# Move the Strassen weight sums of the down projection from GpSimd to VectorE, with three quads per trip and new slab-reuse waits

A Trainium2 kernel in raw Bass, reviewed for correctness before it was run.

## The reference

~~~python
import jax, jax.numpy as jnp
from jax import lax
import numpy as np
D_MODEL = 2048
BATCH = 1
SEQ = 256
DEPTH = 1
CONF_WIDTH = D_MODEL // 2
CONF_KERNEL = 31
SCONV_WIDTH = D_MODEL // 2
SCONV_KERNEL = 3
HEAD_DIM = 64
N_Q_HEADS = (D_MODEL // 2) // HEAD_DIM
N_KV_HEADS = 4
Q_WIDTH = N_Q_HEADS * HEAD_DIM
KV_WIDTH = N_KV_HEADS * HEAD_DIM
WINDOW = 128
BLOCK = 128
N_BRANCH = 3
D_FF = 4 * D_MODEL
RMS_EPS = 1e-6
LN_EPS = 1e-5
IN_SPLITS = (CONF_WIDTH, CONF_WIDTH,
             SCONV_WIDTH, SCONV_WIDTH, SCONV_WIDTH,
             Q_WIDTH, KV_WIDTH, KV_WIDTH,
             N_BRANCH * D_MODEL)
IN_WIDTH = sum(IN_SPLITS)
kernel_name = "hybrid_conformer_shortconv_swa_sink_block"
def rmsnorm(x, g):
    xf = x.astype(jnp.float32)
    y = xf * lax.rsqrt(jnp.mean(xf * xf, axis=-1, keepdims=True) + RMS_EPS)
    return y.astype(x.dtype) * g
def layernorm(x, g, b):
    xf = x.astype(jnp.float32)
    mu = jnp.mean(xf, axis=-1, keepdims=True)
    var = jnp.mean(jnp.square(xf - mu), axis=-1, keepdims=True)
    y = (xf - mu) * lax.rsqrt(var + LN_EPS)
    return y.astype(x.dtype) * g + b
def causal_depthwise_conv(x, w):
    k, c = w.shape
    return lax.conv_general_dilated(
        x, w[:, None, :].astype(x.dtype), window_strides=(1,),
        padding=((k - 1, 0),), dimension_numbers=("NWC", "WIO", "NWC"),
        feature_group_count=c)
def split_columns(u):
    outs, start = [], 0
    for width in IN_SPLITS:
        outs.append(u[..., start:start + width])
        start += width
    return outs
def sliding_window_sink_attention(q, k, v, sinks):
    b, s, _ = q.shape
    nb = s // BLOCK
    grp = N_Q_HEADS // N_KV_HEADS
    qb = q.reshape(b, nb, BLOCK, N_KV_HEADS, grp, HEAD_DIM)
    def band(t):
        t = t.reshape(b, s, N_KV_HEADS, HEAD_DIM)
        prev = jnp.pad(t, ((0, 0), (BLOCK, 0), (0, 0), (0, 0)))[:, :s]
        prev = prev.reshape(b, nb, BLOCK, N_KV_HEADS, HEAD_DIM)
        cur = t.reshape(b, nb, BLOCK, N_KV_HEADS, HEAD_DIM)
        return jnp.concatenate([prev, cur], axis=2)
    kb, vb = band(k), band(v)
    scores = jnp.einsum("bnqhgd,bnkhd->bnhgqk", qb, kb,
                        preferred_element_type=jnp.float32) * (HEAD_DIM ** -0.5)
    blk = jnp.arange(nb)
    qpos = blk[:, None, None] * BLOCK + jnp.arange(BLOCK)[None, :, None]
    kpos = (blk[:, None, None] - 1) * BLOCK + jnp.arange(2 * BLOCK)[None, None, :]
    diff = qpos - kpos
    valid = (diff >= 0) & (diff < WINDOW) & (kpos >= 0)
    scores = jnp.where(valid[None, :, None, None], scores, -jnp.inf)
    sink = sinks.astype(jnp.float32).reshape(1, 1, N_KV_HEADS, grp, 1, 1)
    m = jnp.maximum(jnp.max(scores, axis=-1, keepdims=True), sink)
    p = jnp.exp(scores - m)
    denom = jnp.sum(p, axis=-1, keepdims=True) + jnp.exp(sink - m)
    probs = (p / denom).astype(v.dtype)
    out = jnp.einsum("bnhgqk,bnkhd->bnqhgd", probs, vb)
    return out.reshape(b, s, Q_WIDTH)
def setup_inputs(seed: int = 0) -> dict:
    key = jax.random.key(seed)
    ks = jax.random.split(key, 20)
    f32 = jnp.float32
    def nrm(k, shape, scale):
        return jax.random.normal(k, shape, f32) * scale
    return {
        "x": nrm(ks[0], (BATCH, SEQ, D_MODEL), 1.0),
        "norm_mix_g": 1.0 + nrm(ks[1], (DEPTH, D_MODEL), 0.02),
        "w_in": nrm(ks[2], (DEPTH, D_MODEL, IN_WIDTH), D_MODEL ** -0.5),
        "gate_b": nrm(ks[3], (DEPTH, N_BRANCH, D_MODEL), 0.02),
        "conf_dw": nrm(ks[4], (DEPTH, CONF_KERNEL, CONF_WIDTH), CONF_KERNEL ** -0.5),
        "conf_ln_g": 1.0 + nrm(ks[5], (DEPTH, CONF_WIDTH), 0.02),
        "conf_ln_b": nrm(ks[6], (DEPTH, CONF_WIDTH), 0.02),
        "w_conf_out": nrm(ks[7], (DEPTH, CONF_WIDTH, D_MODEL), CONF_WIDTH ** -0.5),
        "sconv_w": nrm(ks[8], (DEPTH, SCONV_KERNEL, SCONV_WIDTH), SCONV_KERNEL ** -0.5),
        "w_sconv_out": nrm(ks[9], (DEPTH, SCONV_WIDTH, D_MODEL), SCONV_WIDTH ** -0.5),
        "sinks": nrm(ks[10], (DEPTH, N_Q_HEADS), 0.5),
        "w_attn_out": nrm(ks[11], (DEPTH, Q_WIDTH, D_MODEL), Q_WIDTH ** -0.5),
        "w_mix_out": nrm(ks[12], (DEPTH, D_MODEL, D_MODEL), D_MODEL ** -0.5),
        "norm_ffn_g": 1.0 + nrm(ks[13], (DEPTH, D_MODEL), 0.02),
        "w_up": nrm(ks[14], (DEPTH, D_MODEL, D_FF), D_MODEL ** -0.5),
        "w_down": nrm(ks[15], (DEPTH, D_FF, D_MODEL), D_FF ** -0.5),
        "final_g": 1.0 + nrm(ks[16], (D_MODEL,), 0.02),
    }
def reference(x, norm_mix_g, w_in, gate_b, conf_dw, conf_ln_g, conf_ln_b, w_conf_out,
              sconv_w, w_sconv_out, sinks, w_attn_out, w_mix_out, norm_ffn_g,
              w_up, w_down, final_g):
    b, s, d = x.shape
    for l in range(DEPTH):
        h = rmsnorm(x, norm_mix_g[l])
        u = h @ w_in[l]
        a_val, a_gate, b_gate, c_gate, b_h, q, k, v, g = split_columns(u)
        a = a_val * jax.nn.sigmoid(a_gate)
        a = causal_depthwise_conv(a, conf_dw[l])
        a = jax.nn.silu(layernorm(a, conf_ln_g[l], conf_ln_b[l]))
        y_a = a @ w_conf_out[l]
        sc = causal_depthwise_conv(c_gate * b_h, sconv_w[l])
        y_b = (b_gate * sc) @ w_sconv_out[l]
        y_c = sliding_window_sink_attention(q, k, v, sinks[l]) @ w_attn_out[l]
        gates = jax.nn.sigmoid(g.reshape(b, s, N_BRANCH, d) + gate_b[l])
        merged = gates[:, :, 0] * y_a + gates[:, :, 1] * y_b + gates[:, :, 2] * y_c
        x = x + merged @ w_mix_out[l]
        h = rmsnorm(x, norm_ffn_g[l])
        x = x + jnp.square(jax.nn.relu(h @ w_up[l])) @ w_down[l]
    return rmsnorm(x, final_g)
_drawn_inputs = setup_inputs
def setup_inputs(seed=0):
    import zlib
    import numpy as np
    out = dict(_drawn_inputs(seed))
    spreads = {}
    factors = {'norm_mix_g': 2.852,
     'gate_b': 8.0,
     'conf_ln_g': 60.392,
     'conf_ln_b': 64.0,
     'sinks': 64.0,
     'norm_ffn_g': 11.644,
     'final_g': 8.469}
    for name, (base, spread) in spreads.items():
        noise = np.random.default_rng([zlib.crc32(name.encode()), seed]).standard_normal(out[name].shape)
        drawn = base * np.exp(spread * noise) if base else spread * noise
        out[name] = __import__('jax').numpy.asarray(drawn.astype(out[name].dtype))
    for name, factor in factors.items():
        out[name] = (out[name] * factor).astype(out[name].dtype)
    return out
~~~

## The kernel before

This version passed the check below.

Parts that the change does not touch are left out, as marked.

~~~python
import concourse.bass as bass
from concourse import mybir
from contextlib import ExitStack
F32 = mybir.dt.float32
F32R = mybir.dt.float32r
ACT = mybir.ActivationFunctionType
ALU = mybir.AluOpType
AX = mybir.AxisListType
P = 128
D = 2048
SEQ = 256
FF = 4 * D
NT = D // P
W2 = D // 2
HT = W2 // P
TAPS = 31
TAPS3 = 3
HD = 64
HEADS = W2 // HD
KVH = 4
KVW = KVH * HD
BLK = 128
SC = 3 * BLK
MASKED = -3.0e38
RMS_EPS = 1e-6
LN_EPS = 1e-5
COLS = 256
KT = 4
ROWS = KT * P
RING = 4
LOOKAHEAD = 3
KFULL = D // ROWS
DCOLS = 512
DKT = KT * COLS // DCOLS
DROWS = DKT * P
KDOWN = D // DROWS
NBLK = D // DCOLS
C_AVAL, C_AGATE = 0, W2
C_B, C_C, C_BH = 2 * W2, 3 * W2, 4 * W2
C_Q, C_K, C_V = 5 * W2, 6 * W2, 6 * W2 + KVW
C_G = 6 * W2 + 2 * KVW
PR_G2, PR_G1 = 0, 80
PR_LNG, PR_LNB, PR_W3, PR_DW = 128, 136, 144, 256
PR_A, PR_B = 16, 40
class Phase:
    def __init__(self, name, trips, groups, slab0, group0):
        self.name, self.trips, self.slab0, self.group0 = name, trips, slab0, group0
        self.slabs = []
# ... lines 49 to 51 left out
        self.nslabs = len(self.slabs)
        assert self.nslabs % RING == 0
def plan():
    rows = [("glu", 4, [KFULL] * 2), ("short", 4, [KFULL] * 3), ("kv", 1, [KFULL] * 2),
            ("q", 2, [KFULL] * 2),
            ("B", NBLK, [KDOWN, KDOWN // 2]), ("C", NBLK, [KDOWN, KDOWN // 2]), ("A", NBLK, [KDOWN, KDOWN // 2]),
            ("mix", NBLK // 2, [KDOWN] * 2)]
    phases, s, g = {}, 0, 0
    for name, trips, groups in rows:
        ph = phases[name] = Phase(name, trips, groups, s, g)
        s, g = s + trips * ph.nslabs, g + trips * ph.ngroups
    for name, trips, groups in (("up", 4, [KFULL] * 2), ("down", NBLK // 2, [KDOWN] * 2)):
        ph = phases[name] = Phase(name, trips, groups, s, g)
        s, g = s + trips * ph.nslabs, g + trips * ph.ngroups
    return phases
PH = plan()
TOKEN_ROWS = ("B", "C", "A", "mix", "down")
BRANCH = {"A": 0, "B": 1, "C": 2}
ORDER = {"B": 0, "C": 1, "A": 2}
CHUNKS = FF // D
CHUNK_SLABS = sum(PH[name].trips * PH[name].nslabs for name in ("up", "down"))
CHUNK_GROUPS = sum(PH[name].trips * PH[name].ngroups for name in ("up", "down"))
TOTAL = PH["up"].slab0 + CHUNKS * CHUNK_SLABS
ROWS_FIRST = [(0, 0), (0, 2), (1, 0), (1, 2), (0, 1), (1, 1), (0, 3), (1, 3), (0, 4), (1, 4), (0, 5), (1, 5)]
ROWS_LAST = {False: [(0, 7), (1, 7), (0, 6), (1, 6)], True: [(0, 6), (0, 7), (1, 6), (1, 7)]}
P_BANK = {"P1": 0, "P6": 1, "P7": 2, "P5": 3}
T1, T3, T2, T4 = range(4)
S1, S2, S3, S4 = range(4)
P_SUMS = 5
PAIR_QUADS = 4
def last_trip(ph, c, t):
    return ph.name == "down" and isinstance(c, int) and c == CHUNKS - 1 and isinstance(t, int) and t == ph.trips - 1
def order_of(ph, c, t):
    if ph.name != "down":
        return ph.slabs
    return [(n, i, KDOWN) for n, i in ROWS_FIRST + ROWS_LAST[last_trip(ph, c, t)]]
def quads(ph, c, t):
    if ph.name != "down":
        return ()
    return (4, 6, 10) if last_trip(ph, c, t) else (4, 6, 10, 12)
def quad_of(ph, c, t, k):
    return c * (4 * PH["down"].trips) + t * 4 + quads(ph, c, t).index(k)
def pair_of(c, t):
    return c * PH["down"].trips + t
CONV_SHORT = dict(enumerate([2, 2, 2, 1, 2, 2, 2, 0, 1, 1, 1, 0]))
CONV_B = dict(enumerate([1, 1, 2, 1, 0, 2, 2, 1, 1, 1, 2, 1]))
AT = {"scores": (2, 4), "top": (2, 4), "exp": ((3, 3), (6, 6)), "norm": (4, 7), "transpose": (6, 9),
      "copy": (6, 9), "values": (8, 11), "out": 10}
TAPS_SHORT, TAPS_B = sum(CONV_SHORT.values()), sum(CONV_B.values())
assert TAPS_SHORT + TAPS_B == TAPS
MIX_T = 2
X_PARTS = ((0, 256), (256, 512), (512, 1024), (1024, 1536), (1536, 2048))
WARM = 6
WARM_GAP = 6
def walk(eng, body):
    def loop(name, c=0, first=0):
        with eng.Fori(first, PH[name].trips) as t:
            body(PH[name], c, t)
    body(PH["glu"], 0, 0)
    loop("glu", first=1)
    loop("short")
    body(PH["kv"], 0, 0)
    for t in range(PH["q"].trips):
        body(PH["q"], 0, t)
    body("v tokens", 0, 0)
# ... lines 117 to 139 left out
def build(nc, x, norm_mix_g, w_in, gate_b, conf_dw, conf_ln_g, conf_ln_b, w_conf_out, sconv_w,
# ... lines 141 to 144 left out
    with ctx:
        def sb(name, shape, dt=F32):
            return ctx.enter_context(nc.sbuf_tensor(name, shape, dt))
        def sem(name):
            return ctx.enter_context(nc.semaphore(name))
# ... lines 150 to 156 left out
        PADL = TAPS - 1
        GLU_AT = HT * 2 * SEQ
        CONV_AT = GLU_AT + HT * (PADL + SEQ)
        REGION = CONV_AT + HT * SEQ
# ... lines 161 to 215 left out
        acc = ctx.enter_context(nc.psum_tensor("acc", [P, 8, 512], F32))
# ... lines 217 to 250 left out
        def both512(row):
            return row[:, None, :].to_broadcast((P, 2, DCOLS))
        def wide_rows(slab):
            return slab.rearrange("p (k b) n -> p k (b n)", k=DKT)
        def x_turned(i):
# ... lines 256 to 258 left out
        def bank(ph, n):
            if ph.name in ("up", "down"):
                return 4 + 2 * n
            return 2 * n if ph.ngroups == 3 else 2 * (n % 2)
        def half_rows(slab, a):
            return wide_rows(slab)[:, a, :]
        def raw_count(ph, c, t, k):
            return (16 * (ph.slab0 // RING + k // RING + 1) + t * (16 * ph.nslabs // RING)
                    + c * (16 * CHUNK_SLABS // RING))
        @block.sync
        def _(sp):
            def load_x(i):
                cols = slice(*X_PARTS[i])
                sp.dma_start(y_tok[:, :, cols], x[0][:, cols].rearrange("(b p) n -> p b n", p=P)).then_inc(x_in[i], 16)
            def load_slab(ph, c, t, k):
                n, i, _ = order_of(ph, c, t)[k]
                s = slab_of(ph, c, t, k)
                if ph.name in ("B", "C", "A"):
                    b = BRANCH[ph.name]
                    col = t * DCOLS
                    if n:
                        w = (w_conf_out, w_sconv_out, w_attn_out)[b]
                    else:
                        w, col = w_in, col + (C_G + b * D)
                    row = i * DROWS
                else:
                    w, starts = {"glu": (w_in, (C_AVAL, C_AGATE)), "short": (w_in, (C_C, C_BH, C_B)),
                                 "kv": (w_in, (C_K, C_V)), "q": (w_in, (C_Q, C_Q + COLS)),
                                 "mix": (w_mix_out, (0, DCOLS)), "up": (w_up, (0, COLS)),
                                 "down": (w_down, (0, DCOLS))}[ph.name]
                    step = DCOLS * 2 if ph.name in ("mix", "down") else COLS * (1 if ph.name in ("glu", "short") else 2)
                    col = t * step + starts[n]
                    row = i * (DROWS if ph.name in ("mix", "down") else ROWS)
                    if ph.name == "up":
                        col = c * D + col
                    if ph.name == "down":
                        row = c * D + row
                if ph.name in ("up", "down"):
                    summed = c * (2 * PAIR_QUADS * PH["down"].trips) + (t * (2 * PAIR_QUADS) if ph.name == "down" else 0)
                    held = [x for x in quads(ph, c, t) if k - RING in (x, x + 1)]
                    if held:
                        sp.wait_ge(t_raw, quad_of(ph, c, t, held[0]) * 2 + 2)
                    elif k < 2 and not (isinstance(summed, int) and summed == 0):
                        sp.wait_ge(t_raw, summed)
                shared = ph.name == "B"
                if not (isinstance(s, int) and s < RING or shared and k == KDOWN):
                    sp.wait_ge(lo_done, s + (shared and k == KDOWN - 1) - (RING - 1))
                if ph.name in TOKEN_ROWS:
                    sp.dma_start(wide_rows(w_raw[:, k % RING]), w[bass.ds(row, DROWS), bass.ds(col, DCOLS)]
                                 .rearrange("(a p) n -> p a n", p=P)).then_inc(raw_full[k % RING], 16)
                else:
                    sp.dma_start(w_raw[:, k % RING], w[bass.ds(row, ROWS), bass.ds(col, COLS)]
                                 .rearrange("(a p) n -> p a n", p=P)).then_inc(raw_full[k % RING], 16)
            def trip(ph, c, t):
                if ph == "v tokens":
                    return
                for k in range(ph.nslabs):
                    if ph.name == "glu" and isinstance(t, int) and t == 0:
                        if k in (1, 2, 3):
                            load_x(k + 1)
                        if k == 6:
                            load_rows()
                    if ph.name == "q" and k == 2 and t == 0:
                        sp.wait_ge(evac_done, PH["kv"].group0 + 1)
                        for half in range(2):
                            for odd in range(2):
                                sp.dma_start(k_dup[half * HD:(half + 1) * HD, odd:KVH:2, :],
                                             pair[0][odd * HD:(odd + 1) * HD, :, :]).then_inc(k_in, 16)
                    load_slab(ph, c, t, k)
                    if ph.name in BRANCH and k == 4:
                        load_bias(ph, t)
                    if ph.name == "down" and isinstance(c, int) and c == CHUNKS - 1 and t == 0 and k == 8:
                        sp.wait_ge(slab_used, slab_of(ph, c, 0, 0))
                        rows(gf_row[:, :], final_g[None, :].to_broadcast((P, D)), gf_in)
            def load_bias(ph, t):
                b = BRANCH[ph.name]
                rows(bias_row[:, :], gate_b[0][b:b + 1, bass.ds(t * DCOLS, DCOLS)].to_broadcast((P, DCOLS)), bias_in)
            def rows(dst, src, done):
                sp.dma_start(dst, src).then_inc(done, 16)
            def load_rows():
                rows(rows_a[:, :], norm_ffn_g[0].rearrange("(t p) -> t p", p=P), rows_in)
# ... lines 340 to 347 left out
            load_x(1)
            walk(sp, trip)
            for i in range(4):
                b, cols = i // 2, slice((i % 2) * W2, (i % 2 + 1) * W2)
                sp.wait_ge(scaled[i], 1)
                sp.dma_start(out[0][b * P:(b + 1) * P, cols], yg_tok[:, b, cols]).then_inc(stored, 16)
            sp.wait_ge(stored, 64)
        @block.gpsimd
        def _(pool):
            pool.memset(ident[:, :], 0.0).then_inc(zeroed, 1)
            pool.memset(ones[:, :], 1.0).then_inc(consts, 1)
            pool.wait_ge(zeroed, 1)
            pool.affine_select(out=ident[:, :], in_=ident[:, :], compare_op=ALU.not_equal, fill=1.0, base=0,
                               pattern=[[-1, P]], channel_multiplier=1).then_inc(consts, 1)
            pool.memset(mask[:, :], 0.0).then_inc(zeroed, 1)
            pool.wait_ge(zeroed, 2)
            for lo in (0, 2 * BLK):
                pool.affine_select(out=mask[:, lo:lo + BLK], in_=mask[:, lo:lo + BLK], compare_op=ALU.is_ge,
                                   fill=MASKED, base=0, pattern=[[-1, BLK]], channel_multiplier=1).then_inc(consts, 1)
            pool.affine_select(out=mask[:, BLK:2 * BLK], in_=mask[:, BLK:2 * BLK], compare_op=ALU.is_ge,
                               fill=MASKED, base=-1, pattern=[[1, BLK]], channel_multiplier=-1).then_inc(consts, 1)
            def forms_first(ph, c, t, k):
                x, y = k % RING, (k + 1) % RING
                quad = quad_of(ph, c, t, k)
                if not (isinstance(quad, int) and quad == 0):
                    pool.wait_ge(t_lo, quad * 2 - 1)
                pool.wait_ge(raw_full[x], raw_count(ph, c, t, k))
                pool.wait_ge(raw_full[y], raw_count(ph, c, t, k + 1))
                left = w_raw[:, x:x + 2, 0:2, :].rearrange("p s k b -> p s (k b)")
                pool.tensor_tensor(w_sums[:, T1:T3 + 1, :], wide_rows(w_raw[:, y]), left, ALU.subtract).then_inc(t_raw, 1)
            def forms_second(ph, c, t, k):
                x, y = k % RING, (k + 1) % RING
                quad = quad_of(ph, c, t, k)
                pool.wait_ge(t_raw, quad * 2 + 1)
                if not (isinstance(quad, int) and quad == 0):
                    pool.wait_ge(t_lo, quad * 2)
                pool.tensor_tensor(w_sums[:, T2, :], half_rows(w_raw[:, y], 1), w_sums[:, T1, :],
                                  ALU.subtract).then_inc(t_two, 1)
                pool.wait_ge(t_two, quad + 1)
                pool.tensor_tensor(w_sums[:, T4, :], half_rows(w_raw[:, x], 1), w_sums[:, T2, :],
                                  ALU.subtract).then_inc(t_raw, 1)
            def trip(ph, c, t):
                for k in quads(ph, c, t):
                    forms_first(ph, c, t, k)
                    forms_second(ph, c, t, k)
            trip(PH["down"], 0, 0)
            with pool.Fori(1, PH["down"].trips) as t:
                trip(PH["down"], 0, t)
            with pool.Fori(1, CHUNKS - 1) as c:
                with pool.Fori(0, PH["down"].trips) as t:
                    trip(PH["down"], c, t)
            for t in range(PH["down"].trips):
                trip(PH["down"], CHUNKS - 1, t)
        @block.scalar
        def _(act):
            def hi(ph, c, t, k):
                s = slab_of(ph, c, t, k)
                if isinstance(s, int) and s + LOOKAHEAD >= TOTAL:
                    return
                ahead = k + LOOKAHEAD
                act.wait_ge(raw_full[ahead % RING], raw_count(ph, c, t, ahead))
                if not (isinstance(s, int) and s == 0):
                    act.wait_ge(slab_used, s)
                q = ahead % RING
                if ahead - 1 in quads(ph, c, t):
                    act.activation(half_rows(w_hi[:, q], 1), half_rows(w_raw[:, q], 1), ACT.Copy).then_inc(hi_done, 1)
                else:
                    act.activation(w_hi[:, q], w_raw[:, q], ACT.Copy).then_inc(hi_done, 1)
            def forms_hi(ph, c, t, k):
                if k + 2 in quads(ph, c, t):
                    act.wait_ge(t_raw, quad_of(ph, c, t, k + 2) * 2 + 1)
                    act.activation(w_forms[quads(ph, c, t).index(k + 2) % 2][:, 0, 0:2, :], w_sums[:, 0:2, :], ACT.Copy).then_inc(t_hi, 1)
                if k + 1 in quads(ph, c, t):
                    act.wait_ge(t_raw, quad_of(ph, c, t, k + 1) * 2 + 2)
                    act.activation(w_forms[quads(ph, c, t).index(k + 1) % 2][:, 0, 2:4, :], w_sums[:, 2:4, :], ACT.Copy).then_inc(t_hi, 1)
            def first_product(ph, c, t, k):
                if not (isinstance(c, int) and c == 0 and isinstance(t, int) and t == 0):
# ... lines 425 to 451 left out
            def prologue(s):
                act.wait_ge(raw_full[s], 16)
                act.activation(w_hi[:, s], w_raw[:, s], ACT.Copy).then_inc(hi_done, 1)
            act.wait_ge(consts, 1)
            act.activation(tok_stat[:, 1, 0:1], ones[:, 0:1], ACT.Sqrt).then_inc(warm, 1)
# ... lines 457 to 494 left out
            LN = {30: (ln_square, 0), 31: (ln_square, 1), 36: (ln_root,), 39: (ln_sigmoid, 0), 41: (ln_sigmoid, 1),
# ... lines 496 to 502 left out
            def mix_hi(j):
                for m in range(4):
# ... lines 505 to 507 left out
                    act.activation(h_hl[:, tile, 0, :], mix_t(tile), ACT.Copy,
                                   scale=par[:, PR_G2 + tile:PR_G2 + tile + 1]).then_inc(r_hi, 1)
            def trip(ph, c, t):
                if ph == "v tokens":
                    return
                for k in range(ph.nslabs):
# ... lines 514 to 572 left out
                    if ph.name == "up":
# ... lines 574 to 577 left out
                        if ends:
# ... lines 579 to 581 left out
                            if n:
                                act.wait_ge(f_raw, c * 8 + t * 2 + 2)
                                act.activation(a_forms[:, bass.ds(t, 1), 0, :, :].rearrange("p o f n -> p (o f n)"),
                                               pair[2][:, :, :].rearrange("p e n -> p (e n)"), ACT.Copy).then_inc(f_hi, 1)
                    if last_trip(ph, c, t):
                        if k in (3, 8):
                            y_squares(k // 8, [(p_sum, P_SUMS * pair_of(c, t))] * 2)
                        if ends:
                            y_squares(2 * t + n, [(half_sum, g + 1), (evac_done, g + 1)])
            walk(act, trip)
            act.wait_ge(rstd3, 2)
            act.wait_ge(y_gain, 2 * NBLK)
            act.activation(yg_tok[:, 1, 0:W2], yg_tok[:, 1, 0:W2], ACT.Copy, scale=tok_stat[:, 2, 1:2]).then_inc(scaled[2], 1)
        @block.vector
        def _(dve):
            def lo(ph, c, t, k):
                s = slab_of(ph, c, t, k)
                if isinstance(s, int) and s + LOOKAHEAD >= TOTAL:
                    return
                q = (k + LOOKAHEAD) % RING
                dve.wait_ge(hi_done, s + (LOOKAHEAD + 1))
                if k + LOOKAHEAD - 1 in quads(ph, c, t):
                    dve.tensor_tensor(half_rows(w_lo[:, q], 1), half_rows(w_raw[:, q], 1),
                                      half_rows(w_hi[:, q], 1).bitcast(F32), ALU.subtract).then_inc(lo_done, 1)
                else:
                    dve.tensor_tensor(w_lo[:, q], w_raw[:, q], w_hi[:, q].bitcast(F32), ALU.subtract).then_inc(lo_done, 1)
            def forms_lo(ph, c, t, k, part):
                dve.wait_ge(t_hi, quad_of(ph, c, t, k) * 2 + part + 1)
                two = slice(0, 2) if part == 0 else slice(2, 4)
                both_parts = w_forms[quads(ph, c, t).index(k) % 2]
                dve.tensor_tensor(both_parts[:, 1, two, :], w_sums[:, two, :], both_parts[:, 0, two, :].bitcast(F32),
                                  ALU.subtract).then_inc(t_lo, 1)
            def products_in(c, t, s):
                g, last = group_of(PH["down"], c, t, 0), last_trip(PH["down"], c, t)
                cols = [bass.ds(t * 2 * DCOLS + n * DCOLS, DCOLS) for n in range(2)]
                p6, p5 = (acc[:, P_BANK[name], :] for name in ("P6", "P5"))
                read, count = (p_last, 1) if last else (half_sum, 2)
                dve.wait_ge(p_one, pair_of(c, t) + 1)
                dve.wait_ge(slab_used, s + 1)
                dve.tensor_tensor(y_tok[:, 0, cols[0]], p_part[:, :], y_tok[:, 0, cols[0]], ALU.add).then_inc(read, count)
                dve.tensor_tensor(y_tok[:, :, cols[1]], both512(p5), y_tok[:, :, cols[1]], ALU.add).then_inc(p_sum, 1)
                dve.wait_ge(read, 1 if last else g + 2)
                dve.tensor_tensor(p_part[:, :], p6, p_part[:, :], ALU.add).then_inc(p_sum, 1)
            def products_on(c, t):
                base, last = P_SUMS * pair_of(c, t), last_trip(PH["down"], c, t)
                col = bass.ds(t * 2 * DCOLS + DCOLS, DCOLS)
                rows2 = y_tok[:, 1, bass.ds(t * 2 * DCOLS, 2 * DCOLS)].rearrange("p (n w) -> p n w", n=2)
                dve.wait_ge(p_sum, base + 2)
                if not last:
                    dve.wait_ge(evac_done, group_of(PH["down"], c, t, 0) + 2)
                dve.tensor_tensor(y_tok[:, 0, col], p_part[:, :], y_tok[:, 0, col], ALU.add).then_inc(p_sum, 1)
# ... lines 633 to 645 left out
            def a_sums(c, t):
# ... lines 647 to 652 left out
                dve.tensor_tensor(form[S1], third, fourth, ALU.add).then_inc(f_one, 1)
                dve.tensor_tensor(form[S3], first, third, ALU.subtract).then_inc(f_raw, 1)
                dve.wait_ge(f_one, base + 1)
                dve.tensor_tensor(form[S2], form[S1], first, ALU.subtract).then_inc(f_one, 1)
                dve.wait_ge(f_one, base + 2)
                dve.tensor_tensor(form[S4], second_k, form[S2], ALU.subtract).then_inc(f_raw, 1)
            def a_forms_lo(c, t):
                dve.wait_ge(f_hi, c * 4 + t + 1)
                flat = [a_forms[:, bass.ds(t, 1), h, :, :].rearrange("p o f n -> p (o f n)") for h in range(2)]
                dve.tensor_tensor(flat[1], pair[2][:, :, :].rearrange("p e n -> p (e n)"), flat[0].bitcast(F32),
                                  ALU.subtract).then_inc(f_lo, 1)
            def gains(j):
                cols = slice(j * DCOLS, (j + 1) * DCOLS)
# ... lines 666 to 668 left out
            def prologue(s):
                dve.wait_ge(hi_done, s + 1)
                dve.tensor_tensor(w_lo[:, s], w_raw[:, s], w_hi[:, s].bitcast(F32), ALU.subtract).then_inc(lo_done, 1)
            def start_pair(i):
                dve.wait_ge(x_hi, 2 * i + 2)
                for e in range(2):
                    tile = 2 * i + e
                    dve.scalar_tensor_tensor(h_hl[:, tile, 1, :], x_turned(i)[:, e * SEQ:(e + 1) * SEQ],
                                             par[:, PR_G1 + tile:PR_G1 + tile + 1], h_hl[:, tile, 0, :].bitcast(F32),
                                             ALU.mult, ALU.subtract).then_inc(h_lo, 1)
            dve.wait_ge(par_t, 1)
            dve.tensor_copy(par[:, PR_G1:PR_G1 + NT], aux[3][:, PR_G1:PR_G1 + NT]).then_inc(par_ok, 1)
# ... lines 681 to 708 left out
            def top_of(t, p):
# ... lines 710 to 719 left out
                dve.tensor_scalar(neg_top[:, p], top[:, p], -1.0, None, ALU.mult).then_inc(top_step, 1)
                dve.tensor_tensor(sink_d[:, p], sink, top[:, p], ALU.subtract).then_inc(top_step, 1)
            def normalise(t, p):
                dve.wait_ge(exp_done, t * 10 + 5 * p + 5)
# ... lines 724 to 731 left out
            def head_out(t, p):
# ... lines 733 to 736 left out
                dve.tensor_tensor(z_c[:, bass.ds(j, 1), 1, :], aux[p][:, None, 0:SEQ],
                                  z_c[:, bass.ds(j, 1), 0, :].bitcast(F32), ALU.subtract).then_inc(o_step, 1)
            def ln_fold(src, base, part):
                steps = ((pair[2][:, :, :], src(0, 2), src(2, 4)), (pair[1][:, :, :], src(4, 6), src(6, 8)),
# ... lines 741 to 751 left out
            def ln_center(part):
# ... lines 753 to 757 left out
                dve.tensor_tensor(conv[:, tiles, :], conv[:, tiles, :],
                                  stat[:, None, :].to_broadcast((P, 4, SEQ)), ALU.subtract).then_inc(ln_v, 1)
            def ln_sum2(part):
                if part == 0:
# ... lines 762 to 779 left out
            def ln_lo(part):
                dve.wait_ge(ln_act, 12 + part)
                tiles = slice(4 * part, 4 * part + 4)
                dve.tensor_tensor(z_ba[:, tiles, 1, :], conv[:, tiles, :],
                                  z_ba[:, tiles, 0, :].bitcast(F32), ALU.subtract).then_inc(ln_v, 1)
            LN = {24: (ln_sum, 0), 25: (ln_sum, 1), 28: (ln_center, 0), 30: (ln_center, 1), 32: (ln_sum2, 0),
                  34: (ln_sum2, 1), 36: (ln_var,), 37: (ln_rstd,), 38: (ln_norm, 0), 40: (ln_norm, 1),
# ... lines 787 to 799 left out
            def merged_lo(j):
                for m in range(4):
                    tile = 4 * j + m
                    dve.wait_ge(m_hi, tile + 2 - m % 2)
                    dve.tensor_tensor(m_hl[:, tile, 1, :], mix_t(tile), m_hl[:, tile, 0, :].bitcast(F32),
                                      ALU.subtract).then_inc(m_lo, 1)
            def mix_lo(j):
                for m in range(4):
                    tile = 4 * j + m
                    dve.wait_ge(r_hi, tile + 2 - m % 2)
                    dve.scalar_tensor_tensor(h_hl[:, tile, 1, :], mix_t(tile), par[:, PR_G2 + tile:PR_G2 + tile + 1],
                                             h_hl[:, tile, 0, :].bitcast(F32), ALU.mult, ALU.subtract).then_inc(r_lo, 1)
            def final_block(s, g, at):
                cols = slice(D - DCOLS, D)
# ... lines 814 to 847 left out
            def trip(ph, c, t):
# ... lines 849 to 852 left out
                for k in range(ph.nslabs):
                    if ph.name == "B":
                        for p in range(2):
                            if k == AT["norm"][p]:
                                normalise(t, p)
                        if k == 0:
                            dve.wait_ge(v_copied, 1)
                            dve.wait_ge(consts, 5)
                            dve.tensor_copy(v_now[:, :, :], v_tok[:, :, bass.ds(t * HD, HD)]).then_inc(v_ready, 1)
                        taps_b(t, k, 0)
                    if ph.name == "glu" and isinstance(t, int) and t == 0 and k == 4:
                        dve.wait_ge(root1, 1)
                        dve.reciprocal(mix_stat[:, 3, :], mix_stat[:, 2, :]).then_inc(inv1, 1)
                        dve.wait_ge(inv1, 1)
                        spread_diagonal(diag1)
                    if ph.name == "down" and k == 14 and not last_trip(ph, c, t):
                        corner_sums(c, t, 0, slab_of(ph, c, t, k))
                    lo(ph, c, t, k)
                    if k + 2 in quads(ph, c, t):
                        forms_lo(ph, c, t, k + 2, 0)
                    if k + 1 in quads(ph, c, t):
                        forms_lo(ph, c, t, k + 1, 1)
                    n, i, size = order_of(ph, c, t)[k]
                    s, g, ends = slab_of(ph, c, t, k), group_of(ph, c, t, n), i == size - 1
                    if ph.name == "down" and not last_trip(ph, c, t):
                        if k == 13:
                            products_in(c, t, s)
                        if k == 15:
                            corner_sums(c, t, 1, s)
                            products_on(c, t)
                        continue
                    if last_trip(ph, c, t):
                        if k in (7, 8):
                            dve.wait_ge(p_sum, P_SUMS * pair_of(c, t))
                            gains(k - 7)
                        if k == 12:
                            products_in(c, t, slab_of(ph, c, t, 11))
                            products_on(c, t)
                    if ph.name == "glu" and isinstance(t, int) and t == 0:
                        if k == 1:
                            for i in (3, 4):
# ... lines 894 to 991 left out
                    elif ph.name == "short":
# ... lines 993 to 997 left out
                        if n == 2:
# ... lines 999 to 1001 left out
                            dve.tensor_tensor(z_ba[:, bass.ds(t * 2, 2), 1, :], pair[2][:, :, :],
                                              z_ba[:, bass.ds(t * 2, 2), 0, :].bitcast(F32), ALU.subtract).then_inc(z_b_lo, 1)
                    elif ph.name == "q":
                        j = t * 2 + n
# ... lines 1006 to 1028 left out
                    elif ph.name == "up":
# ... lines 1030 to 1038 left out
                        dve.tensor_tensor(m_hl[:, bass.ds(j * 2, 2), 1, :], pair[n][:, :, :],
                                          m_hl[:, bass.ds(j * 2, 2), 0, :].bitcast(F32), ALU.subtract).then_inc(hid_lo, 1)
                        if n:
                            a_forms_lo(c, t)
# ... lines 1043 to 1054 left out
        def _(pe):
            def products(ph, c, t, k, act_hl):
                n, i, size = ph.slabs[k]
                s, g, q = slab_of(ph, c, t, k), group_of(ph, c, t, n), k % RING
                pe.wait_ge(lo_done, s + 1)
                if i == 0 and not (isinstance(g, int) and g < 2):
                    pe.wait_ge(evac_done, g - 1)
                b = bank(ph, n)
                for a in range(KT):
# ... lines 1064 to 1072 left out
                    if first:
                        for m in range(2):
                            pe.matmul(*wide[m], start=True, stop=False)
                        for m in range(2):
                            last = pe.matmul(*narrow[m], start=False, stop=False)
                    else:
                        for m in range(2):
                            pe.matmul(*narrow[m], start=False, stop=False)
                        for m in range(2):
                            last = pe.matmul(*wide[m], start=False, stop=final)
                last.then_inc(slab_used, 1)
            def products_as(ph, c, t, k, act_hl):
                n, i, size = order_of(ph, c, t)[k]
                s, g, q = slab_of(ph, c, t, k), group_of(ph, c, t, n), k % RING
                pe.wait_ge(lo_done, s + 1)
                if i == 0:
                    pe.wait_ge(evac_done, g - 1)
                b = bank(ph, n)
                hi, lo = wide_rows(w_hi[:, q]), wide_rows(w_lo[:, q])
                order = [(a, m) for a in range(DKT) for m in range(2)]
                closing = isinstance(s, int) and s == TOTAL - 1
                if closing:
                    order.sort(key=lambda am: am[1])
                for a, m in order:
                    kt = i * DKT + a
                    first, final = kt == 0, kt == size * DKT - 1
                    if ph.name == "down" and not last_trip(ph, c, t):
                        final = (i, a) == (KDOWN - 2, DKT - 1)
                    h_h, h_l = (act_hl[:, kt, h, m * P:(m + 1) * P] for h in range(2))
                    pe.matmul(acc[:, b + m, :], h_h, hi[:, a, :], start=first, stop=False)
                    pe.matmul(acc[:, b + m, :], h_h, lo[:, a, :], start=False, stop=False)
                    last = pe.matmul(acc[:, b + m, :], h_l, hi[:, a, :], start=False, stop=final)
                    if closing and final and m == 0:
                        last.then_inc(half_ready, 1)
                last.then_inc(slab_used, 1)
            def products_quad(ph, c, t, k):
                s, i = slab_of(ph, c, t, k), order_of(ph, c, t)[k][1]
                quad, first, final = quad_of(ph, c, t, k), k == quads(ph, c, t)[0], k == quads(ph, c, t)[-1]
                w_x, w_y = k % RING, (k + 1) % RING
                both_parts = w_forms[quads(ph, c, t).index(k) % 2]
                def whole(b, kt):
                    return [m_hl[:, kt, h, b * P:(b + 1) * P] for h in range(2)]
                def form(f):
                    return [a_forms[:, i // 2, h, f, :] for h in range(2)]
                def loaded(slot, a):
                    return half_rows(w_hi[:, slot], a), half_rows(w_lo[:, slot], a)
                def summed(f):
                    return both_parts[:, 0, f, :], both_parts[:, 1, f, :]
                def product(at, rows, columns, start, stop):
                    pe.matmul(acc[:, at, :], rows[0], columns[0], start=start, stop=False)
                    pe.matmul(acc[:, at, :], rows[0], columns[1], start=False, stop=False)
                    return pe.matmul(acc[:, at, :], rows[1], columns[0], start=False, stop=stop)
                pe.wait_ge(lo_done, s + 1)
                product(4, whole(0, 2 * i + 1), loaded(w_x, 1), False, False)
                if first and not (isinstance(c, int) and c == 0 and isinstance(t, int) and t == 0):
                    pe.wait_ge(p_sum, pair_of(c, t) * P_SUMS)
                product(P_BANK["P1"], whole(0, 2 * i), loaded(w_x, 0), first, final).then_inc(slab_used, 1)
                pe.wait_ge(lo_done, s + 2)
                pe.wait_ge(f_lo, c * 4 + i // 2 + 1)
                product(6, form(S4), loaded(w_y, 1), False, False)
                pe.wait_ge(t_lo, quad * 2 + 1)
                product(P_BANK["P7"], form(S3), summed(T3), first, final)
                product(P_BANK["P5"], form(S1), summed(T1), first, final)
                pe.wait_ge(t_lo, quad * 2 + 2)
                product(P_BANK["P6"], form(S2), summed(T2), first, final)
                product(5, whole(1, 2 * i + 1), summed(T4), False, False).then_inc(slab_used, 1)
            def transposed(dst, src):
                return pe.transpose(dst, src, ident[0:src.shape[0], 0:src.shape[0]])
            def sum_over_partitions(src_done, value, done):
                pe.wait_ge(src_done, value)
                pe.matmul(aux[2][:, 0:SEQ], ones[:, :], stat[:, :], start=True, stop=True).then_inc(done, 1)
            pe.wait_ge(consts, 2)
            pe.wait_ge(rows_g_in, 16)
# ... lines 1146 to 1202 left out
            OPERAND = {"B": z_ba, "C": z_c, "A": z_ba}
            def trip(ph, c, t):
                if ph == "v tokens":
                    pe.wait_ge(evac_done, PH["kv"].group0 + 2)
# ... lines 1207 to 1294 left out
            def spread_rstd(diagonal, done, at):
                pe.wait_ge(diagonal, 2)
                pe.matmul(at, ones[:, :], stat[:, :], start=True, stop=True).then_inc(done, 1)
            walk(pe, trip)
_INS = ["x", "norm_mix_g", "w_in", "gate_b", "conf_dw", "conf_ln_g", "conf_ln_b", "w_conf_out", "sconv_w",
        "w_sconv_out", "sinks", "w_attn_out", "w_mix_out", "norm_ffn_g", "w_up", "w_down", "final_g"]
def kernel(**inputs):
# ... lines 1302 to 1306 left out
    for name in _INS:
        a = np.ascontiguousarray(inputs[name])
        arrays[f"in_{name}"] = a
        args.append(nc.dram_tensor(f"in_{name}", a.shape, mybir.dt.from_np(a.dtype), kind="ExternalInput").ap())
    args.append(nc.dram_tensor("out_y", (1, SEQ, D), F32, kind="ExternalOutput").ap())
# ... lines 1312 to 1315 left out
~~~

## The change

The down projection forms sums of paired weight slabs (T1 to T4) for a Strassen-style product. The change takes these sums off GpSimd and interleaves them into VectorE's slab loop. It reduces the quads per trip from four to three (two in the last trip), at k = 4, 8 and 12, and reorders the slabs to suit. Since the sums now run on the engine that raises `lo_done`, the loader's `t_raw` waits are replaced by a one-slab-later `lo_done` wait wherever a quad's first slab is overwritten.

~~~diff
--- before.py
+++ after.py
@@ -71,15 +71,15 @@
 CHUNKS = FF // D
 CHUNK_SLABS = sum(PH[name].trips * PH[name].nslabs for name in ("up", "down"))
 CHUNK_GROUPS = sum(PH[name].trips * PH[name].ngroups for name in ("up", "down"))
 TOTAL = PH["up"].slab0 + CHUNKS * CHUNK_SLABS
-ROWS_FIRST = [(0, 0), (0, 2), (1, 0), (1, 2), (0, 1), (1, 1), (0, 3), (1, 3), (0, 4), (1, 4), (0, 5), (1, 5)]
-ROWS_LAST = {False: [(0, 7), (1, 7), (0, 6), (1, 6)], True: [(0, 6), (0, 7), (1, 6), (1, 7)]}
+ROWS_FIRST = [(0, 0), (0, 2), (1, 0), (1, 2), (0, 1), (1, 1), (0, 4), (1, 4), (0, 3), (1, 3)]
+ROWS_LAST = {False: [(0, 6), (1, 6), (0, 5), (1, 5), (0, 7), (1, 7)],
+             True: [(0, 5), (1, 5), (0, 6), (0, 7), (1, 6), (1, 7)]}
 P_BANK = {"P1": 0, "P6": 1, "P7": 2, "P5": 3}
 T1, T3, T2, T4 = range(4)
 S1, S2, S3, S4 = range(4)
 P_SUMS = 5
-PAIR_QUADS = 4
 def last_trip(ph, c, t):
     return ph.name == "down" and isinstance(c, int) and c == CHUNKS - 1 and isinstance(t, int) and t == ph.trips - 1
 def order_of(ph, c, t):
     if ph.name != "down":
@@ -87,11 +87,11 @@
     return [(n, i, KDOWN) for n, i in ROWS_FIRST + ROWS_LAST[last_trip(ph, c, t)]]
 def quads(ph, c, t):
     if ph.name != "down":
         return ()
-    return (4, 6, 10) if last_trip(ph, c, t) else (4, 6, 10, 12)
+    return (4, 8) if last_trip(ph, c, t) else (4, 8, 12)
 def quad_of(ph, c, t, k):
-    return c * (4 * PH["down"].trips) + t * 4 + quads(ph, c, t).index(k)
+    return c * (3 * PH["down"].trips) + t * 3 + quads(ph, c, t).index(k)
 def pair_of(c, t):
     return c * PH["down"].trips + t
 CONV_SHORT = dict(enumerate([2, 2, 2, 1, 2, 2, 2, 0, 1, 1, 1, 0]))
 CONV_B = dict(enumerate([1, 1, 2, 1, 0, 2, 2, 1, 1, 1, 2, 1]))
@@ -292,18 +292,12 @@
                     if ph.name == "up":
                         col = c * D + col
                     if ph.name == "down":
                         row = c * D + row
-                if ph.name in ("up", "down"):
-                    summed = c * (2 * PAIR_QUADS * PH["down"].trips) + (t * (2 * PAIR_QUADS) if ph.name == "down" else 0)
-                    held = [x for x in quads(ph, c, t) if k - RING in (x, x + 1)]
-                    if held:
-                        sp.wait_ge(t_raw, quad_of(ph, c, t, held[0]) * 2 + 2)
-                    elif k < 2 and not (isinstance(summed, int) and summed == 0):
-                        sp.wait_ge(t_raw, summed)
                 shared = ph.name == "B"
+                late = k - RING in quads(ph, c, t) or ph.name in ("up", "down") and k == 2
                 if not (isinstance(s, int) and s < RING or shared and k == KDOWN):
-                    sp.wait_ge(lo_done, s + (shared and k == KDOWN - 1) - (RING - 1))
+                    sp.wait_ge(lo_done, s + (shared and k == KDOWN - 1) + late - (RING - 1))
                 if ph.name in TOKEN_ROWS:
                     sp.dma_start(wide_rows(w_raw[:, k % RING]), w[bass.ds(row, DROWS), bass.ds(col, DCOLS)]
                                  .rearrange("(a p) n -> p a n", p=P)).then_inc(raw_full[k % RING], 16)
                 else:
@@ -365,40 +359,8 @@
                 pool.affine_select(out=mask[:, lo:lo + BLK], in_=mask[:, lo:lo + BLK], compare_op=ALU.is_ge,
                                    fill=MASKED, base=0, pattern=[[-1, BLK]], channel_multiplier=1).then_inc(consts, 1)
             pool.affine_select(out=mask[:, BLK:2 * BLK], in_=mask[:, BLK:2 * BLK], compare_op=ALU.is_ge,
                                fill=MASKED, base=-1, pattern=[[1, BLK]], channel_multiplier=-1).then_inc(consts, 1)
-            def forms_first(ph, c, t, k):
-                x, y = k % RING, (k + 1) % RING
-                quad = quad_of(ph, c, t, k)
-                if not (isinstance(quad, int) and quad == 0):
-                    pool.wait_ge(t_lo, quad * 2 - 1)
-                pool.wait_ge(raw_full[x], raw_count(ph, c, t, k))
-                pool.wait_ge(raw_full[y], raw_count(ph, c, t, k + 1))
-                left = w_raw[:, x:x + 2, 0:2, :].rearrange("p s k b -> p s (k b)")
-                pool.tensor_tensor(w_sums[:, T1:T3 + 1, :], wide_rows(w_raw[:, y]), left, ALU.subtract).then_inc(t_raw, 1)
-            def forms_second(ph, c, t, k):
-                x, y = k % RING, (k + 1) % RING
-                quad = quad_of(ph, c, t, k)
-                pool.wait_ge(t_raw, quad * 2 + 1)
-                if not (isinstance(quad, int) and quad == 0):
-                    pool.wait_ge(t_lo, quad * 2)
-                pool.tensor_tensor(w_sums[:, T2, :], half_rows(w_raw[:, y], 1), w_sums[:, T1, :],
-                                  ALU.subtract).then_inc(t_two, 1)
-                pool.wait_ge(t_two, quad + 1)
-                pool.tensor_tensor(w_sums[:, T4, :], half_rows(w_raw[:, x], 1), w_sums[:, T2, :],
-                                  ALU.subtract).then_inc(t_raw, 1)
-            def trip(ph, c, t):
-                for k in quads(ph, c, t):
-                    forms_first(ph, c, t, k)
-                    forms_second(ph, c, t, k)
-            trip(PH["down"], 0, 0)
-            with pool.Fori(1, PH["down"].trips) as t:
-                trip(PH["down"], 0, t)
-            with pool.Fori(1, CHUNKS - 1) as c:
-                with pool.Fori(0, PH["down"].trips) as t:
-                    trip(PH["down"], c, t)
-            for t in range(PH["down"].trips):
-                trip(PH["down"], CHUNKS - 1, t)
         @block.scalar
         def _(act):
             def hi(ph, c, t, k):
                 s = slab_of(ph, c, t, k)
@@ -604,8 +566,26 @@
                     dve.tensor_tensor(half_rows(w_lo[:, q], 1), half_rows(w_raw[:, q], 1),
                                       half_rows(w_hi[:, q], 1).bitcast(F32), ALU.subtract).then_inc(lo_done, 1)
                 else:
                     dve.tensor_tensor(w_lo[:, q], w_raw[:, q], w_hi[:, q].bitcast(F32), ALU.subtract).then_inc(lo_done, 1)
+            def forms_first(ph, c, t, k):
+                x, y = k % RING, (k + 1) % RING
+                quad = quad_of(ph, c, t, k)
+                if not (isinstance(quad, int) and quad == 0):
+                    dve.wait_ge(t_lo, quad * 2)
+                dve.wait_ge(raw_full[x], raw_count(ph, c, t, k))
+                dve.wait_ge(raw_full[y], raw_count(ph, c, t, k + 1))
+                left = w_raw[:, x:x + 2, 0:2, :].rearrange("p s k b -> p s (k b)")
+                dve.tensor_tensor(w_sums[:, T1:T3 + 1, :], wide_rows(w_raw[:, y]), left, ALU.subtract).then_inc(t_raw, 1)
+            def forms_second(ph, c, t, k):
+                x, y = k % RING, (k + 1) % RING
+                quad = quad_of(ph, c, t, k)
+                dve.wait_ge(t_raw, quad * 2 + 1)
+                dve.tensor_tensor(w_sums[:, T2, :], half_rows(w_raw[:, y], 1), w_sums[:, T1, :],
+                                  ALU.subtract).then_inc(t_two, 1)
+                dve.wait_ge(t_two, quad + 1)
+                dve.tensor_tensor(w_sums[:, T4, :], half_rows(w_raw[:, x], 1), w_sums[:, T2, :],
+                                  ALU.subtract).then_inc(t_raw, 1)
             def forms_lo(ph, c, t, k, part):
                 dve.wait_ge(t_hi, quad_of(ph, c, t, k) * 2 + part + 1)
                 two = slice(0, 2) if part == 0 else slice(2, 4)
                 both_parts = w_forms[quads(ph, c, t).index(k) % 2]
@@ -864,11 +844,15 @@
                         dve.wait_ge(root1, 1)
                         dve.reciprocal(mix_stat[:, 3, :], mix_stat[:, 2, :]).then_inc(inv1, 1)
                         dve.wait_ge(inv1, 1)
                         spread_diagonal(diag1)
+                    if k + 2 in quads(ph, c, t):
+                        forms_second(ph, c, t, k + 2)
                     if ph.name == "down" and k == 14 and not last_trip(ph, c, t):
                         corner_sums(c, t, 0, slab_of(ph, c, t, k))
                     lo(ph, c, t, k)
+                    if k + 3 in quads(ph, c, t):
+                        forms_first(ph, c, t, k + 3)
                     if k + 2 in quads(ph, c, t):
                         forms_lo(ph, c, t, k + 2, 0)
                     if k + 1 in quads(ph, c, t):
                         forms_lo(ph, c, t, k + 1, 1)
@@ -1096,9 +1080,9 @@
                 for a, m in order:
                     kt = i * DKT + a
                     first, final = kt == 0, kt == size * DKT - 1
                     if ph.name == "down" and not last_trip(ph, c, t):
-                        final = (i, a) == (KDOWN - 2, DKT - 1)
+                        final = (i, a) == (KDOWN - 1, DKT - 1)
                     h_h, h_l = (act_hl[:, kt, h, m * P:(m + 1) * P] for h in range(2))
                     pe.matmul(acc[:, b + m, :], h_h, hi[:, a, :], start=first, stop=False)
                     pe.matmul(acc[:, b + m, :], h_h, lo[:, a, :], start=False, stop=False)
                     last = pe.matmul(acc[:, b + m, :], h_l, hi[:, a, :], start=False, stop=final)
~~~

## The check

The check is the build for the chip, then a run in the instruction-level simulator with its race detector on. The run must end, and the outputs must be finite and agree with the reference within bounds. The ways it can end:

A. it passes
B. a data race: two accesses to the same memory (SBUF, PSUM or DRAM) that nothing orders, a PSUM bank conflict among them
C. a semaphore race: a wait that different increments can meet, or an increment or clear that is not ordered with a wait and can change what the wait sees
D. deadlock or hang: instructions wait on each other for ever, whether the build finds the cycle, the simulator stops, or the run times out
E. NaN or inf turns up in an output or on the way
F. wrong values: finite, but they differ from the reference by more than the check allows
G. a read of memory that was never written or still holds another tile's data, or an access out of bounds
H. the build refuses the kernel: no space, an operand or instruction that the hardware rules do not allow, or a check of the builder such as low-precision accumulation
I. the chip stops the program with an error

## The review, before the run

**Slab order and banks.** KDOWN is 8, so a down trip has 16 slabs.
- The new list puts i = 1, 3, 5 at k = 4/5, 8/9, 12/13, and every (n, i) appears once. The last trip has i = 1, 3 as quads.
- All quad rows are odd, so `i // 2` picks valid `a_forms`.
- Each bank opens at i = 0 (k = 0 and 2) and closes at i = 7, which matches `final = (i, a) == (KDOWN - 1, DKT - 1)`.
- P banks start at k = 4 and stop at k = 12 (8 in the last trip). `products_in` waits on slab 13 (11), which is later. Safe.

**Quad counts.** `quad_of` runs 0 to 20 over the seven full trips, then 21 and 22. `t_raw` gains 2 per quad, `t_two` gains 1, and `t_hi` and `t_lo` gain 2 each. The waits `quad * 2 + 1`, `quad * 2 + 2` and `quad + 1` match. Safe.

**`w_sums`.** `forms_first` waits `t_lo` for `quad * 2`, so both ScalarE and VectorE have finished the previous quad. T1 to T2 to T4 is guarded by `t_raw` and `t_two`. ScalarE reads planes 0:2 while `forms_second` writes 2:4. Safe.

**`w_forms`.** With three quads the index parity gives buffers 0, 1, 0, then 0 again in the next trip. The next write is `forms_hi` at k = 2 of the next down trip. ScalarE's per-slab `slab_used` waits order it after PE finished slab 13. Safe.

**Progress.** At k = 9 VectorE waits for slabs 12 and 13. Their loads need `lo_done` of base+10, reached at `lo(6)`. The same holds for k = 1 and 5. The late wait at k = 2 needs only slab s-3. No cycle found.

**`w_raw` reuse, the riskiest part.** `lo(k)` handles slab k+3, so `lo_done >= v` means slabs 0 to v-1 are split. The load of slab s waits for s-3, meaning slab s-4 (same slot) is split. For a quad at q:
- `forms_first` runs at k = q-3, after `lo(q-3)`, which already released slab q.
- `forms_second` runs at k = q-2, before `lo(q-2)`.
- Slot x therefore needs one more count, and slot y does not.

Inside a trip this works. Quad 4's slot is reloaded at k = 8, where `k - RING in quads(ph, c, t)` is true. The wait is base+8+1-3 = base+6, reached by `lo(2)` after `forms_second(4)`. Quad 8 and k = 12 are alike.

Quad 12 is different, because its slot 0 is reloaded across the trip boundary, by k = 0 of the next down trip or the next chunk's up trip. There `k - RING` is -4, so only the second clause can help:

`late = k - RING in quads(ph, c, t) or ph.name in ("up", "down") and k == 2`

It names k = 2, which reloads slot 2 (slab 14, not part of a quad). For k = 0, `late` is false and the wait is `lo_done >= base+16-3 = base+13`. That is met by `lo(9)`, the split of slab 12.

VectorE has yet to run `forms_first(12)`, at k = 9 after that `lo`. It reads `w_raw[:, 0:2, 0:2, :]`. `forms_second(12)` at k = 10 then reads `half_rows(w_raw[:, 0], 1)` for T4.

The 512 KiB DMA into slot 0 is thus unordered against both reads. The old `elif k < 2 ... sp.wait_ge(t_raw, summed)`, which covered this boundary, is gone. No other wait of the sync engine reaches those reads. `raw_full` only tells VectorE that slab 12 arrived, and does not hold back its replacement. The Trainium skill's SBUF page says DMA and engine ports are separate, so no port conflict would hold the write back either.

Slot 1 is fine: k = 1 waits base+14, which is `lo(10)`, after `forms_second(12)`.

This first arises between down trips 0 and 1 of chunk 0, and recurs after every trip with a quad at 12. If the write lands early, T1 and T4 also mix in the wrong weights, but the detector should report the unordered accesses first.

**Least trusted place:** the `late` expression in `load_slab`, for k = 0.

Chances: A 3%, B 89%, C 2%, D 2%, E 0.5%, F 2.5%, G 0.5%, H 0.3%, I 0.2%.

Forecast: B.

## The result

The version failed with a data race.

~~~text
RaceCondition: Single-core race (core 0)
WRITE(w_raw) without proper synchronization with prior op READ(w_raw) which is DVE instruction #1024, but this WRITE is only synchronized with DVE instructions through #1023. The current op is SDMA packets on HWDGE queue of SP (qSPDynamicHW) engines 0,1,2,3,4,5,6,7,8,9,10,11,12,13,14,15 (#357 on engine 0).
Prior Instruction I-5360 : DVE TensorTensor wait:S[raw_full1]>=1312 out=[dt.float32@w_sums_72_set:[[2048, 128], [1, 1024]]] in=[dt.float32@w_raw_set+1024:[[4096, 128], [1, 1024]], dt.float32@w_raw_set:[[4096, 128], [1024, 2], [1, 512]]] op=AluOpType.subtract  update:S[t_raw]++1
Current Instruction I-833 :  SP DMACopy wait:S[lo_done]>=325 out=[dt.float32@w_raw_set:[[4096, 128], [512, 2], [1, 512]]] in=[dt.float32@in_w_down_set+1024:[[2048, 128], [262144, 2], [1, 512]]] queue=qSPDynamicHW mode=Copy oob_is_err=True cce_op=AluOpType.bypass single_packet=False ant_dge_precooked=True  update:S[raw_full0]+=16
~~~

## The repair

A later version passed the same check. Against the failing version:

~~~diff
--- before.py
+++ after.py
@@ -288,19 +288,19 @@
                                  "down": (w_down, (0, DCOLS))}[ph.name]
                     step = DCOLS * 2 if ph.name in ("mix", "down") else COLS * (1 if ph.name in ("glu", "short") else 2)
                     col = t * step + starts[n]
                     row = i * (DROWS if ph.name in ("mix", "down") else ROWS)
                     if ph.name == "up":
                         col = c * D + col
                     if ph.name == "down":
                         row = c * D + row
                 shared = ph.name == "B"
-                late = k - RING in quads(ph, c, t) or ph.name in ("up", "down") and k == 2
+                late = k - RING in quads(ph, c, t) or ph.name in ("up", "down") and k == 0
                 if not (isinstance(s, int) and s < RING or shared and k == KDOWN):
                     sp.wait_ge(lo_done, s + (shared and k == KDOWN - 1) + late - (RING - 1))
                 if ph.name in TOKEN_ROWS:
                     sp.dma_start(wide_rows(w_raw[:, k % RING]), w[bass.ds(row, DROWS), bass.ds(col, DCOLS)]
                                  .rearrange("(a p) n -> p a n", p=P)).then_inc(raw_full[k % RING], 16)
                 else:
                     sp.dma_start(w_raw[:, k % RING], w[bass.ds(row, ROWS), bass.ds(col, COLS)]
                                  .rearrange("(a p) n -> p a n", p=P)).then_inc(raw_full[k % RING], 16)
             def trip(ph, c, t):
~~~

## Why

**The fault.** In the new `load_slab`, the only extra protection for a quad's first slab is this line:

`late = k - RING in quads(ph, c, t) or ph.name in ("up", "down") and k == 2`

VectorE raises `lo_done` once per slab, and `lo(k)` splits slab k+3. Without `late`, the load of slab s waits for `lo_done >= s - 3`, which says that slab s-4, the previous tenant of the slot, has been split. For a quad at q, `forms_first` is issued at k = q-3 directly after `lo(q-3)`, the instruction that raises exactly that count. `forms_second` follows at k = q-2, before `lo(q-2)`. The quad's first slot therefore needs one count more.

Inside a trip, `k - RING in quads(...)` gives that count at k = 8 and k = 12. The slab of quad 12 sits in slot 0, and its replacement is the load at k = 0 of the following trip. There `k - RING` is -4, and the second clause names k = 2, which reloads slot 2, a slot no quad reads. So k = 0 gets no extra count.

**The message in numbers.**
- Summing the slabs of the phases before it gives 280 at the start of `up` and 312 at the start of `down`.
- The write takes `w_down` from element 1024, which is row 0, column 1024: c = 0, t = 1, n = 0, i = 0, hence k = 0. Its slab is 312 + 16 = 328, and 328 - 3 = 325 is the printed `lo_done` wait.
- The read waits for `raw_full1` of 1312. By `raw_count`, k = 13 of trip 0 gives 16 * (78 + 3 + 1) = 1312. It is `forms_first` for quad 12 of trip 0, reading slots 0 and 1.
- `lo_done` reaches 325 at `lo(9)` of trip 0, which splits slab 324. `forms_first(12)` comes next. This agrees with the tool: the write is ordered through DVE #1023 and the read is #1024.

By the code, the T4 subtraction in `forms_second(12)` reads the same slot and is equally uncovered. The other boundary, from the second down trip of a chunk to the next `up` trip, has the same gap. The tool reported one pair only, so these are not shown separately.

**How the change opened the gap.** The earlier version held k < 2 with `sp.wait_ge(t_raw, summed)`, a count of all the sums of earlier trips. The change removed that wait and put the `late` term in its place.

**The repair.** One token differs: `k == 2` becomes `k == 0`. The wait for slab 328 becomes 326, raised by `lo(10)`, which splits slab 325. In VectorE's order `lo(10)` stands after `forms_first(12)` and `forms_second(12)`, so both reads precede the write. The same holds where an `up` trip follows a down trip. This is a real ordering, so it cures the fault.

Dropping the extra count at k = 2 is not part of the cure: that load's ordinary wait already covers slab 14, and the extra count could only delay it. Slot 1 needs nothing, because k = 1 already waits for the count `lo(10)` raises. Where the trip before is an `up` trip, the extra count at k = 0 guards no quad and can only delay the load.

The evidence does not settle whether wrong or mixed weights would have reached the sums or the output. The detector stopped the run first.

## On a chip

Yes, it could do harm: nothing orders the incoming slab against the two VectorE reads, so T1 and T4, and T2 through T1, could be built from the next trip's weights with no error raised. The Trainium skill's "SBUF — State Buffer" page says that DMA and engine accesses use separate ports and cannot contend with each other; whether the write would land in time to spoil a read is not shown.

## The review in hindsight

The review named the cause and chose the right letter. The deciding step was to follow slot 0 over the trip boundary instead of stopping at the in-trip reloads: "There `k - RING` is -4, so only the second clause can help", followed by placing `lo(9)` before `forms_first(12)` in VectorE's order. Its base+13 is the printed 325 with base 312, and its "between down trips 0 and 1 of chunk 0" is the reported pair.

One small flaw: "T1 and T4 also mix in the wrong weights" leaves out T2. `forms_second` computes T2 from `w_sums[:, T1, :]`, so a wrong T1 spoils T2 as well.

## What to carry to other kernels

When a dedicated "reads finished" wait is replaced by an offset on a counter that the same engine already raises, find the instruction that raises the awaited value and check that it is a compute instruction or a drain, that every read of the slot by that engine stands before it in that engine's order, and that reads by other engines are waited for before it. Do this for each slot of the ring, and again at each loop boundary, where a test such as `k - RING in quads(...)` cannot see the previous trip. A special case for the first slabs of a trip should be checked by its slot number: k % RING must be the slot that the late reader uses.
